# MoE phase: how many experts are dispatched singly before pairing begins, and how long the weight stream borrows buffers

A Trainium2 kernel in Tile, reviewed for correctness before it was run.

## The reference

~~~python
import math
import jax, jax.numpy as jnp
from jax import lax
import numpy as np
D_MODEL = 1024
BATCH = 1
SEQ = 256
DEPTH = 2
N_GROUPS = 4
GROUP_WIDTH = D_MODEL // N_GROUPS
MIX_WIDTH = N_GROUPS * GROUP_WIDTH
HEAD_DIM = 64
GROUP_HEADS = GROUP_WIDTH // HEAD_DIM
N_IN_SLICES = 10
ROPE_THETA = 10000.0
MOBA_BLOCK = 256
MOBA_TOPK = 3
MOBA_QCHUNK = 16
DILATED_CONFIGS = ((128, 1), (512, 4), (2048, 16))
GMLP_CHUNK = 128
GMLP_GROUPS = 4
CONV_WIDTH = 31
D_FF_DENSE = 2816
N_EXPERTS = 8
TOP_K = 2
D_FF_EXPERT = 3584
MOE_ROW_BLOCK = 256
N_DENSE_LAYERS = (DEPTH + 1) // 2
N_MOE_LAYERS = DEPTH // 2
NORM_EPS = 1e-6
NEG_INF = -1e30
ATTN_SCALE = HEAD_DIM ** -0.5
kernel_name = 'hybrid_moba_dilated_gmlp_conformer_moe_block'
def rmsnorm(x, g):
    xf = x.astype(jnp.float32)
    y = xf * lax.rsqrt(jnp.mean(xf * xf, axis=-1, keepdims=True) + NORM_EPS)
    return (y * g.astype(jnp.float32)).astype(x.dtype)
def layernorm(x):
    xf = x.astype(jnp.float32)
    mu = jnp.mean(xf, axis=-1, keepdims=True)
    var = jnp.mean(jnp.square(xf - mu), axis=-1, keepdims=True)
    return ((xf - mu) * lax.rsqrt(var + NORM_EPS)).astype(x.dtype)
def rope(x, positions):
    half = HEAD_DIM // 2
    inv_freq = jnp.power(ROPE_THETA, -jnp.arange(half, dtype=jnp.float32) / half)
    ang = positions.astype(jnp.float32)[..., None] * inv_freq
    cos = jnp.cos(ang)[:, :, None, :]
    sin = jnp.sin(ang)[:, :, None, :]
    x1 = x[..., :half].astype(jnp.float32)
    x2 = x[..., half:].astype(jnp.float32)
    return jnp.concatenate([x1 * cos - x2 * sin, x2 * cos + x1 * sin], axis=-1).astype(x.dtype)
def swiglu(x, w_gate, w_up, w_down):
    return (jax.nn.silu(x @ w_gate) * (x @ w_up)) @ w_down
def moba_attention(q, k, v):
    B, S, H, D = q.shape
    s_pad = -(-S // MOBA_BLOCK) * MOBA_BLOCK
    n_blk = s_pad // MOBA_BLOCK
    pad = ((0, 0), (0, s_pad - S), (0, 0), (0, 0))
    q, k, v = (jnp.pad(t, pad).transpose(0, 2, 1, 3) for t in (q, k, v))
    kb = k.reshape(B, H, n_blk, MOBA_BLOCK, D)
    vb = v.reshape(B, H, n_blk, MOBA_BLOCK, D)
    k_mean = jnp.mean(kb.astype(jnp.float32), axis=3)
    gate = jnp.einsum('bhsd,bhnd->bhsn', q.astype(jnp.float32), k_mean)
    q_blk = jnp.arange(s_pad) // MOBA_BLOCK
    past = jnp.arange(n_blk)[None, :] < q_blk[:, None]
    gate = jnp.where(past, gate, NEG_INF)
    n_sel = min(MOBA_TOPK, n_blk)
    _, sel = lax.top_k(gate, n_sel)
    sel_ok = sel < q_blk[:, None]
    n_chunks = s_pad // MOBA_QCHUNK
    def to_chunks(t):
        return jnp.moveaxis(t.reshape(B, H, n_chunks, MOBA_QCHUNK, *t.shape[3:]), 2, 0)
    b_idx = jnp.arange(B)[:, None, None, None]
    h_idx = jnp.arange(H)[None, :, None, None]
    key_off = jnp.arange(MOBA_BLOCK)
    q_off = jnp.arange(MOBA_QCHUNK)
    def chunk(args):
        qc, selc, okc, start = args
        blk = start // MOBA_BLOCK
        k_own = lax.dynamic_index_in_dim(kb, blk, axis=2, keepdims=False)
        v_own = lax.dynamic_index_in_dim(vb, blk, axis=2, keepdims=False)
        causal = (blk * MOBA_BLOCK + key_off)[None, :] <= (start + q_off)[:, None]
        s_own = jnp.einsum('bhqd,bhkd->bhqk', qc, k_own).astype(jnp.float32) * ATTN_SCALE
        s_own = jnp.where(causal, s_own, NEG_INF)
        k_g = kb[b_idx, h_idx, selc]
        v_g = vb[b_idx, h_idx, selc]
        s_sel = jnp.einsum('bhqd,bhqnkd->bhqnk', qc, k_g).astype(jnp.float32) * ATTN_SCALE
        s_sel = jnp.where(okc[..., None], s_sel, NEG_INF).reshape(B, H, MOBA_QCHUNK, n_sel * MOBA_BLOCK)
        p = jax.nn.softmax(jnp.concatenate([s_own, s_sel], axis=-1), axis=-1)
        p_own = p[..., :MOBA_BLOCK]
        p_sel = p[..., MOBA_BLOCK:].reshape(B, H, MOBA_QCHUNK, n_sel, MOBA_BLOCK)
        return (jnp.einsum('bhqk,bhkd->bhqd', p_own, v_own)
                + jnp.einsum('bhqnk,bhqnkd->bhqd', p_sel, v_g))
    starts = jnp.arange(n_chunks, dtype=jnp.int32) * MOBA_QCHUNK
    out = lax.map(chunk, (to_chunks(q), to_chunks(sel), to_chunks(sel_ok), starts))
    out = jnp.moveaxis(out, 0, 2).reshape(B, H, s_pad, D)[:, :, :S]
    return out.transpose(0, 2, 1, 3).astype(q.dtype)
def strided_window_attention(q, k, v, span, dil):
    B, S, H, D = q.shape
    L = S // dil
    blk = span
    l_pad = -(-L // blk) * blk
    nb = l_pad // blk
    def sub(t):
        t = t.reshape(B, L, dil, H, D).transpose(0, 2, 3, 1, 4)
        t = jnp.pad(t, ((0, 0), (0, 0), (0, 0), (0, l_pad - L), (0, 0)))
        return t.reshape(B, dil, H, nb, blk, D)
    def band_keys(t):
        prev = jnp.pad(t, ((0, 0), (0, 0), (0, 0), (1, 0), (0, 0), (0, 0)))[:, :, :, :-1]
        return jnp.concatenate([prev, t], axis=4)
    qs = sub(q)
    k_span = band_keys(sub(k))
    v_span = band_keys(sub(v))
    qi = jnp.arange(blk)[:, None]
    kj = jnp.arange(2 * blk)[None, :]
    rel = blk + qi - kj
    band = (rel >= 0) & (rel <= span)
    not_first = jnp.arange(nb)[:, None, None] > 0
    mask = band[None] & (not_first | (kj >= blk)[None])
    s = jnp.einsum('bghnqd,bghnkd->bghnqk', qs, k_span).astype(jnp.float32) * ATTN_SCALE
    s = jnp.where(mask, s, NEG_INF)
    m = jnp.max(s, axis=-1, keepdims=True)
    p = jnp.exp(s - m)
    den = jnp.sum(p, axis=-1, keepdims=True)
    o = jnp.einsum('bghnqk,bghnkd->bghnqd', p, v_span) / den
    lse = (m + jnp.log(den))[..., 0]
    o = o.reshape(B, dil, H, l_pad, D)[:, :, :, :L].transpose(0, 3, 1, 2, 4).reshape(B, S, H, D)
    lse = lse.reshape(B, dil, H, l_pad)[..., :L].transpose(0, 3, 1, 2).reshape(B, S, H)
    return o, lse
def dilated_attention(q, k, v):
    outs, lses = zip(*[strided_window_attention(q, k, v, w // d, d) for (w, d) in DILATED_CONFIGS])
    o = jnp.stack(outs)
    wts = jax.nn.softmax(jnp.stack(lses), axis=0)
    return jnp.sum(wts[..., None] * o, axis=0).astype(q.dtype)
def spatial_gating(u, v, ws, b):
    B, S, C = v.shape
    n_chunk = S // GMLP_CHUNK
    vg = layernorm(v).reshape(B, n_chunk, GMLP_CHUNK, GMLP_GROUPS, C // GMLP_GROUPS)
    causal = jnp.tril(jnp.ones((GMLP_CHUNK, GMLP_CHUNK), dtype=bool))
    w = jnp.where(causal, ws, 0)
    z = jnp.einsum('gts,bnsgc->bntgc', w, vg) + b.T[:, :, None]
    return u * z.reshape(B, S, C)
def conv_module(a, g, conv_w, conv_b, ln_g, ln_b):
    x = a * jax.nn.sigmoid(g)
    C = x.shape[-1]
    y = lax.conv_general_dilated(x, conv_w[:, None, :], window_strides=(1,),
                                 padding=((CONV_WIDTH - 1, 0),),
                                 dimension_numbers=('NWC', 'WIO', 'NWC'),
                                 feature_group_count=C) + conv_b
    y = layernorm(y) * ln_g + ln_b
    return jax.nn.silu(y)
def hybrid_mixer(h, positions, w_in, w_out, group_g, gmlp_ws, gmlp_b,
                 conv_w, conv_b, conv_ln_g, conv_ln_b):
    B, S, _ = h.shape
    qa, ka, va, qb, kb, vb, u, vg, ga, gg = jnp.split(h @ w_in, N_IN_SLICES, axis=-1)
    def heads(t):
        return t.reshape(B, S, GROUP_HEADS, HEAD_DIM)
    o_a = moba_attention(rope(heads(qa), positions), rope(heads(ka), positions), heads(va))
    o_b = dilated_attention(rope(heads(qb), positions), rope(heads(kb), positions), heads(vb))
    o_c = spatial_gating(jax.nn.gelu(u), jax.nn.gelu(vg), gmlp_ws, gmlp_b)
    o_d = conv_module(ga, gg, conv_w, conv_b, conv_ln_g, conv_ln_b)
    mix = jnp.concatenate([o_a.reshape(B, S, GROUP_WIDTH), o_b.reshape(B, S, GROUP_WIDTH), o_c, o_d], axis=-1)
    mix = rmsnorm(mix.reshape(B, S, N_GROUPS, GROUP_WIDTH), group_g).reshape(B, S, MIX_WIDTH)
    return mix @ w_out
def moe_swiglu(h, router_w, router_b, w_gate, w_up, w_down):
    B, S, D = h.shape
    n_tok = B * S
    n_assign = n_tok * TOP_K
    xt = h.reshape(n_tok, D)
    logits = (xt @ router_w).astype(jnp.float32) + router_b.astype(jnp.float32)
    top_logit, top_idx = lax.top_k(logits, TOP_K)
    gates = jax.nn.softmax(top_logit, axis=-1).reshape(n_assign)
    expert = top_idx.reshape(n_assign)
    order = jnp.argsort(expert)
    e_sorted = expert[order]
    tok_sorted = order // TOP_K
    g_sorted = gates[order]
    counts = jnp.bincount(expert, length=N_EXPERTS)
    starts = jnp.cumsum(counts) - counts
    padded = (counts + MOE_ROW_BLOCK - 1) // MOE_ROW_BLOCK * MOE_ROW_BLOCK
    pad_end = jnp.cumsum(padded)
    pad_start = pad_end - padded
    dest = pad_start[e_sorted] + jnp.arange(n_assign) - starts[e_sorted]
    n_blocks = -(-n_assign // MOE_ROW_BLOCK) + N_EXPERTS
    rows = jnp.zeros((n_blocks * MOE_ROW_BLOCK, D), h.dtype).at[dest].set(xt[tok_sorted])
    block_expert = jnp.clip(jnp.searchsorted(pad_end, jnp.arange(n_blocks) * MOE_ROW_BLOCK, side='right'),
                            0, N_EXPERTS - 1)
    def run_block(args):
        xb, e = args
        return swiglu(xb, w_gate[e], w_up[e], w_down[e])
    out = lax.map(run_block, (rows.reshape(n_blocks, MOE_ROW_BLOCK, D), block_expert)).reshape(-1, D)
    y = jax.ops.segment_sum(out[dest] * g_sorted[:, None], tok_sorted, num_segments=n_tok)
    return y.reshape(B, S, D).astype(h.dtype)
def setup_inputs(seed: int = 0) -> dict:
    key = jax.random.key(seed)
    ks = jax.random.split(key, 26)
    def nrm(k, shape, scale):
        return jax.random.normal(k, shape, jnp.float32) * scale
    def gain(k, shape):
        return 1.0 + 0.05 * jax.random.normal(k, shape, jnp.float32)
    positions = (jax.random.randint(ks[2], (BATCH, 1), 0, 4096, dtype=jnp.int32)
                 + jnp.arange(SEQ, dtype=jnp.int32)[None, :])
    return {
        'x': nrm(ks[0], (BATCH, SEQ, D_MODEL), 1.0),
        'c': nrm(ks[1], (BATCH, D_MODEL), 1.0),
        'positions': positions,
        'ada_w': nrm(ks[3], (DEPTH, D_MODEL, 6 * D_MODEL), 0.5 * D_MODEL ** -0.5),
        'ada_b': nrm(ks[4], (DEPTH, 6 * D_MODEL), 0.02),
        'mix_pre_g': gain(ks[5], (DEPTH, D_MODEL)),
        'mix_post_g': gain(ks[6], (DEPTH, D_MODEL)),
        'ffn_pre_g': gain(ks[7], (DEPTH, D_MODEL)),
        'ffn_post_g': gain(ks[8], (DEPTH, D_MODEL)),
        'w_in': nrm(ks[9], (DEPTH, D_MODEL, N_IN_SLICES * GROUP_WIDTH), D_MODEL ** -0.5),
        'w_out': nrm(ks[10], (DEPTH, MIX_WIDTH, D_MODEL), MIX_WIDTH ** -0.5),
        'group_out_g': gain(ks[11], (DEPTH, N_GROUPS, GROUP_WIDTH)),
        'gmlp_ws': nrm(ks[12], (DEPTH, GMLP_GROUPS, GMLP_CHUNK, GMLP_CHUNK), GMLP_CHUNK ** -0.5),
        'gmlp_b': gain(ks[13], (DEPTH, GMLP_GROUPS, GMLP_CHUNK)),
        'conv_w': nrm(ks[14], (DEPTH, CONV_WIDTH, GROUP_WIDTH), CONV_WIDTH ** -0.5),
        'conv_b': nrm(ks[15], (DEPTH, GROUP_WIDTH), 0.02),
        'conv_ln_g': gain(ks[16], (DEPTH, GROUP_WIDTH)),
        'conv_ln_b': nrm(ks[17], (DEPTH, GROUP_WIDTH), 0.02),
        'ffn_w_gate': nrm(ks[18], (N_DENSE_LAYERS, D_MODEL, D_FF_DENSE), D_MODEL ** -0.5),
        'ffn_w_up': nrm(ks[19], (N_DENSE_LAYERS, D_MODEL, D_FF_DENSE), D_MODEL ** -0.5),
        'ffn_w_down': nrm(ks[20], (N_DENSE_LAYERS, D_FF_DENSE, D_MODEL), D_FF_DENSE ** -0.5),
        'router_w': nrm(ks[21], (N_MOE_LAYERS, D_MODEL, N_EXPERTS), D_MODEL ** -0.5),
        'router_b': nrm(ks[22], (N_MOE_LAYERS, N_EXPERTS), 0.01),
        'moe_w_gate': nrm(ks[23], (N_MOE_LAYERS, N_EXPERTS, D_MODEL, D_FF_EXPERT), D_MODEL ** -0.5),
        'moe_w_up': nrm(ks[24], (N_MOE_LAYERS, N_EXPERTS, D_MODEL, D_FF_EXPERT), D_MODEL ** -0.5),
        'moe_w_down': nrm(ks[25], (N_MOE_LAYERS, N_EXPERTS, D_FF_EXPERT, D_MODEL), D_FF_EXPERT ** -0.5),
    }
def reference(x, c, positions, ada_w, ada_b, mix_pre_g, mix_post_g, ffn_pre_g, ffn_post_g,
              w_in, w_out, group_out_g, gmlp_ws, gmlp_b, conv_w, conv_b, conv_ln_g, conv_ln_b,
              ffn_w_gate, ffn_w_up, ffn_w_down, router_w, router_b, moe_w_gate, moe_w_up, moe_w_down):
    c_act = jax.nn.silu(c)
    for layer in range(DEPTH):
        mod = c_act @ ada_w[layer] + ada_b[layer]
        sh_m, sc_m, gt_m, sh_f, sc_f, gt_f = (t[:, None, :] for t in jnp.split(mod, 6, axis=-1))
        h = rmsnorm(x, mix_pre_g[layer]) * (1 + sc_m) + sh_m
        y = hybrid_mixer(h, positions, w_in[layer], w_out[layer], group_out_g[layer],
                         gmlp_ws[layer], gmlp_b[layer], conv_w[layer], conv_b[layer],
                         conv_ln_g[layer], conv_ln_b[layer])
        x = x + gt_m * rmsnorm(y, mix_post_g[layer])
        h = rmsnorm(x, ffn_pre_g[layer]) * (1 + sc_f) + sh_f
        i = layer // 2
        if layer % 2 == 0:
            y = swiglu(h, ffn_w_gate[i], ffn_w_up[i], ffn_w_down[i])
        else:
            y = moe_swiglu(h, router_w[i], router_b[i], moe_w_gate[i], moe_w_up[i], moe_w_down[i])
        x = x + gt_f * rmsnorm(y, ffn_post_g[layer])
    return x
_drawn_inputs = setup_inputs
def setup_inputs(seed=0):
    import zlib
    import numpy as np
    out = dict(_drawn_inputs(seed))
    spreads = {}
    factors = {'gmlp_b': 14.602, 'conv_b': 3.048, 'conv_ln_g': 7.959, 'conv_ln_b': 31.28, 'router_b': 8.0}
    for name, (base, spread) in spreads.items():
        noise = np.random.default_rng([zlib.crc32(name.encode()), seed]).standard_normal(out[name].shape)
        drawn = base * np.exp(spread * noise) if base else spread * noise
        out[name] = __import__('jax').numpy.asarray(drawn.astype(out[name].dtype))
    for name, factor in factors.items():
        out[name] = (out[name] * factor).astype(out[name].dtype)
    return out
~~~

## The kernel before

This version passed the check below.

Parts that the change does not touch are left out, as marked.

~~~python
import math
from contextlib import ExitStack, contextmanager
from functools import partial
import numpy as _np
import concourse.bass as bass
import concourse.tile as tile
from concourse import mybir
from concourse._compat import with_exitstack
F = mybir.dt.float32
FR = mybir.dt.float32r
I32 = mybir.dt.int32
AF = mybir.ActivationFunctionType
OP = mybir.AluOpType
P = 128
D = 1024
S = 256
KC = D // P
NL = 2
EPS = 1e-6
HD = 64
NE = 8
FF = 2816
FE = 3584
CW = 31
UN = 2048
HU = UN // 2
RAW, RAW1, RAW2, RAW4 = 4, 1, 5, 1
HL = 6
HX, OVER = 4, 3
AHEAD = 2
R0, RND, RND2 = 2, 1, 4
ENDM, LATE = 18, 2
CAPS = (P, 64) * 4
NTH = (7, 0, 6, 1, 5, 2, 4, 3)
MAN = {mybir.EngineType.Pool}
SET = MAN | {mybir.EngineType.DVE, mybir.EngineType.Activation}
ALL = SET | {mybir.EngineType.PE}
BIG = 3.0e38
ADA_V = tuple((1, s) for s in (0, 1, 5, 3, 4))
VEC = {}
_o = 0
for _n, _w in (("c", KC), ("ada_b", NL * 6 * KC), ("mix_pre", NL * KC), ("ffn_pre", NL * KC),
               ("mix_post", NL * KC), ("ffn_post", NL * KC), ("group_g", NL * KC),
               ("conv_w", NL * 2 * CW), ("conv_b", NL * 2), ("gmlp_b", NL * 4), ("router", KC * NE),
               ("freq", 32)):
    VEC[_n] = (_o, _w)
    _o += _w
NV = _o
CON, CON2, CON3 = {}, {}, {}
for _c, _l in ((CON, (("ident", P), ("ones", P), ("upper", P), ("iota", P), ("before", NE * NE))),
               (CON2, (("tri", P), ("maskA", S), ("maskB", S))),
               (CON3, (("nth", NE),))):
    _o = 0
    for _n, _w in _l:
        _c[_n] = (_o, _w)
        _o += _w
    _c[None] = _o
NCON, NCON2, NCON3 = CON.pop(None), CON2.pop(None), CON3.pop(None)
ROWS = {}
_o = 0
for _n, _w in (("ln_g", NL * S), ("ln_b", NL * S)):
    ROWS[_n] = (_o, _w)
    _o += _w
NROW = _o
def fr(ap):
    return ap.bitcast(FR)
@with_exitstack
def kernel_body(ctx: ExitStack, tc: tile.TileContext, a: dict):
    nc = tc.nc
    V, A, G, T, SY = nc.vector, nc.scalar, nc.gpsimd, nc.tensor, nc.sync
    const = ctx.enter_context(tc.tile_pool(name="const", bufs=1))
    rawp = ctx.enter_context(tc.tile_pool(name="rawp", bufs=RAW))
    hip = ctx.enter_context(tc.tile_pool(name="hip", bufs=HL))
    lop = ctx.enter_context(tc.tile_pool(name="lop", bufs=HL))
    small = ctx.enter_context(tc.tile_pool(name="small", bufs=3))
    mmp = ctx.enter_context(tc.tile_pool(name="mmp", bufs=4, space=bass.MemoryType.PSUM))
    trp = ctx.enter_context(tc.tile_pool(name="trp", bufs=2, space=bass.MemoryType.PSUM))
    accp = ctx.enter_context(tc.tile_pool(name="accp", bufs=2, space=bass.MemoryType.PSUM))
    sqp = ctx.enter_context(tc.tile_pool(name="sqp", bufs=1))
    hTp = ctx.enter_context(tc.tile_pool(name="hTp", bufs=1))
    early = ExitStack()
    pre = early.enter_context(tc.tile_pool(name="pre", bufs=1))
    rawp1 = early.enter_context(tc.tile_pool(name="rawp1", bufs=RAW1))
    con = const.tile([P, NCON], F, name="con")
    con2 = pre.tile([P, NCON2], F, name="con2")
    vec = pre.tile([P, NV], F, name="vec")
    rows = pre.tile([P, NROW], F, name="rows")
    rbias = const.tile([P, NE], F, name="rbias")
    posi = const.tile([P, 2], I32, name="posi")
    x = const.tile([P, 2, D], F, name="x")
    gw = pre.tile([P, NL, 4, P], F, name="gw")
    half_ = const.tile([P, 4], F, name="half")
    G.memset(half_, -0.5)
    con3 = {}
    def cn(n):
        if n in CON3:
            o, w = CON3[n]
            return con3[0][:, o:o + w]
        o, w = CON[n] if n in CON else CON2[n]
        return (con if n in CON else con2)[:, o:o + w]
    def vc(n, i, w=KC):
        o = VEC[n][0] + i
        return vec[:, o:o + w]
    ident, ones = cn("ident"), cn("ones")
    def mm_t(name):
        return mmp.tile([P, 512], F, name=name, tag="mm")
    def tr_t(name):
        return trp.tile([P, 4, P], F, name=name, tag="tr")
    def acc_t(name):
        return accp.tile([P, 512], F, name=name, tag="acc")
    def raw_tile(pool):
        return pool.tile([P, UN], F, name="raw", tag="raw")
    def where(src):
        return src() if callable(src) else src
    ring = {"slots": [rawp] * RAW + [rawp1] * RAW1, "n": 0, "ready": [], "last": None}
    def slot():
        if ring.get("first"):
            return ring["first"].pop(0)
        ring["n"] += 1
        return ring["slots"][(ring["n"] - 1) % len(ring["slots"])]
    def load(src, pool=None):
        if ring["ready"]:
            return ring["ready"].pop(0)
        pool = pool or slot()
        t = pool() if callable(pool) else raw_tile(pool)
        src = where(src)
        with ExitStack() as s:
            if ring.get("first") and ring["last"]:
                s.enter_context(tc.issue_after(ring["last"].ins))
            ring["last"] = SY.dma_start(t, src)
        return t
    spill = {}
    def part(raw, i, later=None):
        if spill:
            hi, lo = spill["parts"][i]
        else:
            hi = hip.tile([P, HU], F, name="hi", tag="hi")
            lo = lop.tile([P, HU], F, name="lo", tag="lo")
        A.copy(fr(hi), raw[:, i * HU:(i + 1) * HU])
        def low():
            V.tensor_sub(fr(lo), raw[:, i * HU:(i + 1) * HU], hi)
        low() if later is None else later.append(low)
        return hi, lo
    def split(src):
        raw = load(src)
        return [part(raw, i) for i in range(2)]
    region = ExitStack()
    def order(engines):
        region.close()
        region.enter_context(tc.manual_schedule(engines=engines))
    done = []
    @contextmanager
    def behind():
        with ExitStack() as s:
            for ins in done:
                s.enter_context(tc.issue_after(ins.ins))
            yield
    units, whole = [], set()
    ahead = {"half": 0, "raw": None, "parts": {}, "taken": 0}
    def half(later=None):
        u, i = divmod(ahead["half"], 2)
        if u in whole:
            if i == 0:
                ahead["parts"][u] = load(units[u], ahead["whole"])
            ahead["half"] += 1
        elif u < len(units):
            if i == 0:
                ahead["raw"] = load(units[u], ahead.pop(u, None))
            ahead["parts"].setdefault(u, []).append(part(ahead["raw"], i, later))
            ahead["half"] += 1
    def take():
        u = ahead["taken"]
        ahead["taken"] += 1
        return ahead["parts"][u]
    def mms(todo):
        for ps, xh, xl, w, off, n, first, last in todo:
            hi, o = w[off // HU][0], off % HU
            T.matmul(ps, fr(xh), fr(hi[:, o:o + n]), start=first, stop=False)
            T.matmul(ps, fr(xl), fr(hi[:, o:o + n]), start=False, stop=False)
        for ps, xh, xl, w, off, n, first, last in todo:
            lo, o = w[off // HU][1], off % HU
            T.matmul(ps, fr(xh), fr(lo[:, o:o + n]), start=False, stop=last)
    def rsqrt(dst, ms, k, mul, add):
        t = small.tile([P, k], F, name="nt", tag="nt")
        if isinstance(mul, float):
            ins = V.tensor_scalar(t, ms, mul, add, op0=OP.mult, op1=OP.add)
        else:
            ins = V.scalar_tensor_tensor(t, ms, add, mul, op0=OP.add, op1=OP.add)
        G.tensor_tensor(dst, t, half_[:, :k], op=OP.pow)
        return ins
    aside = {"junk": lambda n: pre.tile([P, n], F, name="junk", tag="junk"),
             "diag": lambda shape: pre.tile(shape, F, name="diag", tag="diag", bufs=1),
             "gate": lambda: pre.tile([P, D], F, name="gate", tag="gate")}
    def meansq(dst, src, n, of):
        return A.activation(aside["junk"](n), src, AF.Square, scale=of ** -0.5, accum_out=dst)
    sil = pre.tile([P, KC], F, name="sil")
    sil32 = pre.tile([P, KC, 32], F, name="sil32")
    sc = pre.tile([P, 2, 2, 32], F, name="sc")
    mod = const.tile([P, NL, 6, KC], F, name="mod")
    def silu_c():
        V.tensor_scalar(sil, vc("c", 0), 0.5, None, op0=OP.mult)
        th = small.tile([P, KC], F, name="cth", bufs=1)
        A.activation(th, sil, AF.Tanh)
        V.scalar_tensor_tensor(sil, th, 1.0, sil, op0=OP.add, op1=OP.mult)
        V.tensor_copy(sil32, sil[:, :, None].to_broadcast([P, KC, 32]))
    def angles():
        with tc.tile_pool(name="ang", bufs=1) as angp:
            posf = angp.tile([P, 2], F, name="posf")
            V.tensor_copy(posf, posi)
            ang = angp.tile([P, 2, 32], F, name="ang")
            for b in range(2):
                V.tensor_scalar(ang[:, b, :], vc("freq", 0, 32), posf[:, b:b + 1], None, op0=OP.mult)
            MAGIC = 12582912.0
            C1 = 6.28125
            C2 = float(_np.float32(_np.round((2 * math.pi - C1) * 2 ** 22) / 2 ** 22))
            C3 = float(_np.float32(2 * math.pi - C1 - C2))
            for i, ph in enumerate((0.25, 0.0)):
                k = angp.tile([P, 2, 32], F, name=f"k{i}")
                V.tensor_scalar(k, ang, 1.0 / (2 * math.pi), ph, op0=OP.mult, op1=OP.add)
                V.tensor_scalar(k, k, MAGIC, None, op0=OP.add)
                V.tensor_scalar(k, k, MAGIC, None, op0=OP.subtract)
                r = angp.tile([P, 2, 32], F, name=f"r{i}")
                V.scalar_tensor_tensor(r, k, -C1, ang, op0=OP.mult, op1=OP.add)
                V.scalar_tensor_tensor(r, k, -C2, r, op0=OP.mult, op1=OP.add)
                V.scalar_tensor_tensor(r, k, -C3, r, op0=OP.mult, op1=OP.add)
                if i == 0:
                    V.tensor_scalar(r, r, math.pi / 2, None, op0=OP.add)
                V.tensor_scalar(r, r, 3.14159, -3.14159, op0=OP.min, op1=OP.max)
                A.activation(sc[:, i], r, AF.Sin)
    def ada_done(l, s, k0=0, w=KC):
        m = mod[:, l, s, k0:k0 + w]
# ... lines 232 to 237 left out
    def ada_v(l, ss):
        for s in ss:
            for u in range(4):
                raw = load(a["ada_w"][l, s, u])
                for j in range(2):
                    k = 2 * u + j
                    junk = spare["pool"].tile([P, D], F, name="ajunk", tag="ajunk", bufs=1)
# ... lines 245 to 249 left out
    def ada_first(s, n):
# ... lines 251 to 259 left out
        acc = sqp.tile([P, 512], F, name="afirst", tag="k4", bufs=2)
# ... lines 261 to 269 left out
    def ada_t(l, s, bank):
# ... lines 271 to 279 left out
        acc = sqp.tile([P, D], F, name="arow", tag="k4", bufs=2)
# ... lines 281 to 293 left out
    dram = ctx.enter_context(tc.tile_pool(name="dram", bufs=1, space=bass.MemoryType.DRAM))
    def gate_row(l, s):
        tp = tr_t("gps").rearrange("p a b -> p (a b)")[:KC, :P]
        T.transpose(tp, mod[:, l, s, :], ident)
        r = pre.tile([KC, P], F, name="grow", tag="grow")
        A.copy(r, tp)
        row = dram.tile([KC, P], F, name=f"gate{l}{s}")
        SY.dma_start(row, r)
        return row
    def prenorm(l, f):
        hT = [hTp.tile([P, KC, S], F, name=f"hT{i}", tag=f"hT{i}") for i in range(2)]
        xn = {}
        def scale(b):
            st = small.tile([P, 4], F, name="pst", tag="pst")
# ... lines 308 to 310 left out
            xn[b] = sqp.tile([P, D], F, name="xn", tag="k4", bufs=2)
# ... lines 312 to 315 left out
        def turn(b):
            hf = sqp.tile([P, KC, P], F, name="hfl", tag="k4", bufs=2)
# ... lines 318 to 333 left out
    def firstnorm(l, f):
        hT, _, _ = prenorm(l, f)
        at = {}
        def normed(xT):
            at[0] = xT
            xn = []
            for b in range(2):
                st = small.tile([P, 4], F, name="pst", tag="pst")
# ... lines 342 to 344 left out
                xn.append(sqp.tile([P, D], F, name="xn", tag="k4", bufs=2))
# ... lines 346 to 370 left out
    def postnorm(b, y, g, beside=lambda: None):
        st = small.tile([P, 4], F, name="qst", tag="qst")
        tt = sqp.tile([P, D], F, name="pnt", tag="k4", bufs=2)
# ... lines 374 to 404 left out
    def mixer(l, hT, pending, close, spare, opening=None):
        with ExitStack() as s:
            mp = s.enter_context(tc.tile_pool(name=f"mx{l}", bufs=1))
            m2 = s.enter_context(tc.tile_pool(name=f"mx2{l}", bufs=2))
            at = {}
            if opening:
                xT = mp.tile([P, KC, S], F, name="xT0", tag="mix")
            else:
                at["mix"] = mp.tile([P, 2, D], F, name="mix", tag="mix")
            qk = mp.tile([P, 2, 4, S], F, name="qk", tag="qk")
            qkT = [qk[:, i] for i in range(2)]
            ahead["whole"] = s.enter_context(tc.tile_pool(name=f"wo{l}", bufs=2))
            vs = mp.tile([P, 2, 512], F, name="vs")
            xp = mp.tile([P, 2, CW - 1 + S], F, name="xp")
# ... lines 419 to 430 left out
            def rope_a(i, b):
                t1 = m2.tile([P, 8, 2, 32], F, name="t1", tag="w5", bufs=3)
                t2 = m2.tile([P, 8, 2, 32], F, name="t2", tag="w5", bufs=3)
# ... lines 434 to 437 left out
                r = m2.tile([P, 8, 2, 32], F, name="roped", tag="w5", bufs=3)
# ... lines 439 to 447 left out
            def cin_a(b):
                tg = m2.tile([P, S], F, name="tg", tag="w2", bufs=4)
                A.activation(tg, ps[0, b][:, S:], AF.Tanh, scale=0.5)
                at["gl", b] = m2.tile([P, S], F, name="gl", tag="w2", bufs=4)
# ... lines 452 to 457 left out
            cy = [mp.tile([P, S], F, name=f"cy{h}") for h in range(2)]
# ... lines 459 to 468 left out
            def cout_a(b):
                if b == 0:
                    at["cst"] = mp.tile([P, 2, 6], F, name="cst")
                    at["cmv"] = mp.tile([P, 2, 2], F, name="cmv")
                    at["crs"] = mp.tile([P, 2], F, name="crs")
# ... lines 474 to 480 left out
                z = m2.tile([P, S], F, name="cz", tag="w2", bufs=4)
# ... lines 482 to 485 left out
                tz = m2.tile([P, S], F, name="tz", tag="w2", bufs=4)
# ... lines 487 to 490 left out
            def score(i, b, hs):
                nk = (b + 1) * P
                mask = cn("maskB" if i else "maskA")[:, S - nk:]
                if hs[0] == 0:
                    at["nm", i, b] = small.tile([P, 4], F, name="nm", tag="nm")
                    at["den", i, b] = small.tile([P, 8], F, name="den", tag="den", bufs=4)
                    at["pr", i, b] = mp.tile([P, 4, nk], F, name="pr", tag=f"pr{b}")
                nm, den, pr = at["nm", i, b], at["den", i, b], at["pr", i, b]
                for h in hs:
# ... lines 500 to 503 left out
                    s_ = m2.tile([P, S], F, name="s_", tag="w2", bufs=4)
# ... lines 505 to 508 left out
            def probs(i, b):
                pr = at["pr", i, b]
                pt = at["pt", i, b] = m2.tile([P, 4 * (b + 1), P], F, name="pt", tag=f"pt{b}", bufs=1)
# ... lines 512 to 528 left out
            def gmlp_a(b):
                if b == 0:
                    at["gst"] = mp.tile([P, 2, 6], F, name="gst")
                    at["gmv"] = mp.tile([P, 2, 2], F, name="gmv")
                    at["grs"] = mp.tile([P, 2], F, name="grs")
                    at["gel"] = mp.tile([P, 2, 512], F, name="gel")
                st, mv, rs, gel = at["gst"], at["gmv"], at["grs"], at["gel"]
                p = ps[3, b]
                sq = m2.tile([P, 512], F, name="gsq", tag="w5", bufs=3)
# ... lines 538 to 544 left out
            def gmlp_b(b):
                mv, rs, gel = at["gmv"], at["grs"], at["gel"]
                vn = m2.tile([P, S], F, name="vn", tag="w2", bufs=4)
# ... lines 548 to 552 left out
                zb = m2.tile([P, S], F, name="zb", tag="w2", bufs=4)
# ... lines 554 to 558 left out
            def group_a(g, b):
                st = small.tile([P, 2], F, name="mst", tag="mst")
# ... lines 561 to 564 left out
            def group_b(g, b):
                m = at["mix"][:, b, g * S:(g + 1) * S]
                if not mT:
                    mT[0] = mp.tile([P, KC, S], F, name="mT", tag="qk")
# ... lines 569 to 627 left out
            for j, (n, b, u) in enumerate(order0 if opening else order1):
# ... lines 629 to 632 left out
                if j == (3 if opening else 1):
                    pending()
                    if opening:
                        at["mix"] = mp.tile([P, 2, D], F, name="mix", tag="mix")
# ... lines 637 to 650 left out
    def dense(l, hT, pending, close, spare):
        with ExitStack() as s:
            fp = s.enter_context(tc.tile_pool(name="ffn", bufs=1))
            f2 = spare["pool"] = s.enter_context(tc.tile_pool(name="ffn2", bufs=2))
            aT = [fp.tile([P, FF // P, S], F, name=f"aT{i}") for i in range(2)]
# ... lines 656 to 658 left out
            spare["sil"] = fp.tile([P, D], F, name="silr")
# ... lines 660 to 687 left out
            def silu(i, n, b, p):
                res[i, b] = f2.tile([P, 512], F, name="g_", tag="g_", bufs=4)
# ... lines 690 to 739 left out
    lg = const.tile([P, 2, NE], F, name="lg")
    rx = const.tile([P, 2], F, name="rx")
    above = const.tile([P, 2, NE], F, name="above")
    sel = const.tile([P, 2, NE], F, name="sel")
    srx = const.tile([P, 2, NE], F, name="srx")
    rank = const.tile([P, 2, NE], F, name="rank")
    wr = const.tile([P, KC, NE], F, name="wr")
# ... lines 747 to 750 left out
    def router(l):
        ws = pre.tile([P, KC, NE], F, name="ws")
        cs = pre.tile([P, NE], F, name="cs")
# ... lines 754 to 760 left out
        psr["xt"] = hTp.tile([P, KC, S], F, name="xt", tag="hT1")
    def turnx(b):
        st = small.tile([P, 4], F, name="rst", tag="pst")
# ... lines 764 to 822 left out
    def moe(l):
        with ExitStack() as s:
            ep = s.enter_context(tc.tile_pool(name="moe", bufs=1))
            e2 = s.enter_context(tc.tile_pool(name="moe2", bufs=2))
            rp = s.enter_context(tc.tile_pool(name="route", bufs=1))
            pools = ("yp", 1), ("htp", 2), ("xp", 1), ("rawp3", 1), ("rawp4", RAW4), ("rawp2", RAW2), ("rawp5", 1)
            yp, htp, xp, rawp3, rawp4, rawp2, rawp5 = [
                s.enter_context(tc.tile_pool(name=n, bufs=k, reuse_waits="tile")) for n, k in pools]
            turns = [rawp] * R0 + [rawp2] * RAW2 + [rawp] * (RAW - R0 - 1) + [rawp4] * RAW4 + [rawp3, rawp, rawp5]
            some = [htp] * 2 + [lambda: xp.tile([P, UN], F, name="raw", tag="hT2")]
            first = turns + [yp] + some + [lambda: hTp.tile([P, UN], F, name="raw", tag="hT1")]
            ring.update(n=0, slots=turns, first=first + (turns + [yp] + some) * RND + (turns + some) * RND2)
            gax = ep.tile([P, 2, NE], F, name="gax")
            cnt = ep.tile([P, 1 + 2 * NE], I32, name="cnt")
            con3[0] = ep.tile([P, NCON3], F, name="con3")
            SY.dma_start(con3[0], a["con3"])
            at = ep.tile([P, 6, NE], F, name="at")
            beyond = ep.tile([P, 2, NE], F, name="beyond")
            m = rp.tile([P, 2], F, name="m")
            count, nth = above[:, 0], above[:, 1]
            aside["diag"] = lambda shape: e2.tile(shape, F, name="diag", tag="diag", bufs=1)
            def halves(b, n):
                if not ht:
                    ht.extend(htp.tile([P, 2, D], F, name=f"ht{i}", tag="raw") for i in range(2))
# ... lines 847 to 850 left out
            X = mybir.AxisListType.X
            bc = [P, NE, NE]
            def places():
                room = sqp.tile([P, D], F, name="places", tag="k4", bufs=2)
# ... lines 855 to 876 left out
            def weights():
                room = sqp.tile([P, D], F, name="places", tag="k4", bufs=2)
# ... lines 879 to 896 left out
            def rest():
                room = sqp.tile([P, D], F, name="places", tag="k4", bufs=2)
# ... lines 899 to 955 left out
            def space(name, k, bufs):
                return spill[name] if name in spill else e2.tile([P, k, P], F, name=name, tag=name, bufs=bufs)
            def dispatch(es, base):
                first = base or es[0] < HX
                J = len(es)
                K = 4 // J
# ... lines 962 to 975 left out
                for j, e in enumerate(es):
                    t = 0 if base else e % 2 if e < HX else j and 2 - (e - HX) // 2 % 2
                    xe.append((xp if t == 2 else hTp).tile([P, 2, KC, P], F, name="xT", tag=f"hT{t}"))
                def onehot(b):
# ... lines 980 to 998 left out
                def modulate(tp, q, engine):
                    fl = sqp.tile([P, 4, P], F, name="fl", tag="k4", bufs=2)
# ... lines 1001 to 1042 left out
                def back(j):
# ... lines 1044 to 1051 left out
                    gs[j] = e2.tile([P, 1], F, name="gs", tag="gs2" if base else "gs")
# ... lines 1053 to 1059 left out
            def scatter(acc, ohT, gs, fresh):
                if len(acc) == 1:
                    eo = [sqp.tile([P, 2, 512], F, name="eo", tag="k4", bufs=2)]
                    eo = [eo[0][:, j:j + 1] for j in range(2)]
                else:
                    eo = [sqp.tile([P, 2, 512], F, name=f"eo{j}", tag="k4", bufs=2) for j in range(2)]
                def add(b):
                    for n in range(2):
# ... lines 1068 to 1074 left out
                        if fresh and b == n == 0:
                            y.append(yp.tile([P, 2, D], F, name="y", tag="raw"))
# ... lines 1077 to 1082 left out
            def finish(acc, ohT, gs):
                eo = sqp.tile([P, 2, 512], F, name="eo", tag="k4", bufs=2)
# ... lines 1085 to 1087 left out
                st = [small.tile([P, 4], F, name="qst", tag="qst") for _ in range(2)]
# ... lines 1089 to 1115 left out
            def experts(base):
                NT = FE // 512
# ... lines 1118 to 1156 left out
                def silu(h):
                    if base:
                        h["act"] = sqp.tile([P, D], F, name="act", tag="k4", bufs=2)[:, :512]
                    else:
                        h["act"] = e2.tile([P, 512], F, name="act", tag="act", bufs=1)
# ... lines 1162 to 1226 left out
                for n in range(len(tiles) + 1):
                    if n < len(tiles):
# ... lines 1229 to 1232 left out
                        for m in range(2):
                            for u in range(2):
# ... lines 1235 to 1238 left out
                                step(unit("moe_gu", e, 2 * i + u, m), (up_plain if small_ else up)(e, i, m, u, h), follow,
                                     small_)
                        if e == HX - 1 and i < 4:
                            steps[-3][2].append((1, partial(halves, i // 2, i % 2)))
                        if i == NT - 3 and e != NE - 1:
                            d = {}
                            s0 = steps[-4][2]
                            if e + 1 < HX or (e + 1 - HX) % 2 == 0:
                                es = [e + 1] if e + 1 < HX else [e + 1, e + 2]
                                s0.append((1, lambda d=d, es=es: d.update(todo=start(*es)[0])))
                                for t in range(2 + 2 * len(es)):
# ... lines 1250 to 1252 left out
                    if n:
                        e, i = tiles[n - 1]
                        for u in range(2):
# ... lines 1256 to 1261 left out
                            step(unit("moe_dn", e, 2 * i + u), (down_plain if small_ else down)(e, i, u, hs[n - 1]), follow,
                                 small_)
                        if (e, i) == (OVER, 0):
                            cut = len(steps)
                steps[-10][2].insert(0, (1, lambda: sums(0)))
# ... lines 1267 to 1275 left out
            def overflow(srcs):
# ... lines 1277 to 1289 left out
                spill["parts"] = [(hip.tile([P, HU], F, name="hi", tag="hi"),
                                   lop.tile([P, HU], F, name="lo", tag="lo")) for _ in range(2)]
# ... lines 1292 to 1464 left out
def kernel(**inputs):
# ... lines 1466 to 1471 left out
    for name, v in _layout(inputs).items():
        arrays[f"in_{name}_dram"] = v
        aps[name] = nc.dram_tensor(f"in_{name}_dram", v.shape, _mybir.dt.from_np(v.dtype), kind="ExternalInput").ap()
    aps["out"] = nc.dram_tensor("out_0_dram", (S, D), _mybir.dt.float32, kind="ExternalOutput").ap()
# ... lines 1476 to 1480 left out
~~~

## The change

The change starts paired dispatch two experts earlier. Experts 0 and 1 are gathered alone, and experts 2 to 7 are gathered as [2,3], [4,5], [6,7] from the split activations held in `ht`. Those activations and the odd pair member's `xT` take over buffers that the weight stream borrows, so the borrowing rounds are shortened to match. The author wants less dispatch work, at the price of a shallower weight prefetch for some experts.

~~~diff
--- before.py
+++ after.py
@@ -25,11 +25,11 @@
 UN = 2048
 HU = UN // 2
 RAW, RAW1, RAW2, RAW4 = 4, 1, 5, 1
 HL = 6
-HX, OVER = 4, 3
+HX, OVER = 2, 3
 AHEAD = 2
-R0, RND, RND2 = 2, 1, 4
+R0, RND, RND2 = 2, 1, 0
 ENDM, LATE = 18, 2
 CAPS = (P, 64) * 4
 NTH = (7, 0, 6, 1, 5, 2, 4, 3)
 MAN = {mybir.EngineType.Pool}
~~~

## The check

The check is the build for the chip, then a run in the instruction-level simulator with its race detector on. The run must end, and the outputs must be finite and agree with the reference within bounds. The ways it can end:

A. it passes
B. a data race: two accesses to the same memory (SBUF, PSUM or DRAM) that nothing orders, a PSUM bank conflict among them
C. a semaphore race: a wait that different increments can meet, or an increment or clear that is not ordered with a wait and can change what the wait sees
D. deadlock or hang: instructions wait on each other for ever, whether the build finds the cycle, the simulator stops, or the run times out
E. NaN or inf turns up in an output or on the way
F. wrong values: finite, but they differ from the reference by more than the check allows
G. a read of memory that was never written or still holds another tile's data, or an access out of bounds
H. the build refuses the kernel: no space, an operand or instruction that the hardware rules do not allow, or a check of the builder such as low-precision accumulation
I. the chip stops the program with an error

## The review, before the run

**Borrowed buffers against the stream (greatest risk).**
- `turns` has 2+5+1+1+3 = 12 entries and `some` has 3. `first` was 17 + 16 + 4·15 = 93 loads and is now 17 + 16 = 33.
- The last borrowed slots are `yp` at load 29, `htp` at loads 30 and 31, and `xp`/`hT2` at load 32.
- Each tile position has four `moe_gu` steps plus two `moe_dn` steps of the previous tile. Step 32 therefore lies at e=0, i=5.
- `ht` is first written by `halves`, now at `e == HX - 1` = 1, i=0, around step 41. Code order in `htp` is loads 30 and 31, then `ht`. The margin is about nine steps.
- One more `RND2` round would end at load 47, past step 41, and the later `htp` loads would queue behind `ht`. Zero is the value that fits.
- These loads belong to expert 0. If it runs split, as its capacity of 128 suggests, each raw tile is released after `A.copy` and `V.tensor_sub`.
- The margin assumes few units are preloaded from the older ring.

**`xT` rotation.** With HX=2, `t` is 0, 1 for experts 0, 1, then 0, 2, 0, 1, 0, 2.
- [2,3] is dispatched at e=1, i=4. Expert 1 is reading `hT1`, `hT0` is finished by expert 0, and `hT2` was last used by load 32.
- [4,5] is dispatched at e=3. Expert 3 reads `hT2`, while `hT0` and `hT1` are free.
- [6,7] is dispatched at e=5. Expert 5 reads `hT1`, while `hT0` and `hT2` are free.
- No live tile is displaced.

**Pair boundaries.** `(e + 1 - HX) % 2 == 0` fires at e=1, 3, 5, so every expert from 2 to 7 is dispatched exactly once. All four `halves` calls (e=1, i=0..3) precede the pair dispatch at i=4, as they did at e=3 before.

**`yp` and `hT1`.** Their last stream uses are loads 29 and 16, both unchanged. They still precede `y` and expert 1's `xT`.

**Ring phase.** The removed 60 loads are five full turns of 12. `ring["n"]` therefore selects the same pool for every load from 93 on, including the loads around the overflow branch. Loads 32 to 91 lose the `issue_after` chain, which later loads never had. Slot waits still order each behind the earlier users of its slot.

**Overflow in the middle of a pair (least trusted).**
- `OVER` stays 3, so the cut after the down step of (3,0) now falls inside pair [2,3]. Before, it followed a single expert.
- Base dispatch takes `t = 0`, that is `hT0`. Expert 2's gate and up matmuls are finished there, and expert 4 takes it only at e=3, i=4. The occupant at the cut is the same as before.
- Expert 3 now sits in `hT2` instead of `hT1`. No visible line of the overflow path allocates `hT2`.
- `gs` uses `gs2` for base, and hi/lo come from `spill["parts"]`.
- The one-hot tiles go through `space`. If `back(1)` for expert 3 runs at the same place in its expert as a single's `back` did, the count of live tiles at the cut is unchanged. Those lines are left out, and one more one-hot tile held across the cut would show as a slot deadlock at build.
- `halves` used to straddle the cut. It now lies wholly before it, which is simpler.

**PSUM.** Expert 3 is odd with capacity 64 in both versions, so the accumulator banks held at the cut should be unchanged. Paired dispatch already ran for [4,5] and [6,7].

**Space, shapes, numerics.** No pool or tag is added, and the paired tile sizes were already in the maxima. The borrowed 2048-float raw tile matches `[P, 2, KC, P]`. Experts 2 and 3 now use the hi/lo gather that experts 4 to 7 passed with. The router is upstream and untouched.

**Races.** Tile adds the waits for the accesses that it sees, pairs of TensorE instructions apart, and no manual semaphore is involved.

Chances: A 0.76, B 0.01, C 0.01, D 0.11, E 0.01, F 0.03, G 0.02, H 0.04, I 0.01.

Forecast: A.

## The result

The version passed the check. It also gave the right result on a Trainium2 chip.

## An earlier try

An earlier version of this change deadlocked:

~~~text
DeadlockException: Deadlock detected!
Tile raw_5291 (needed by I-5292, InstDMACopy from kernel.py::130) is waiting for a slot of tag 'raw' (without tag= or offset=, a tile's tag is its name) of pool 'htp' (bufs=2); all of that tag's slots are held by ht0_5274, ht1_5275.
If the tiles on a line above must be live at the same time, raise bufs= for their tag or give some of them another tag.
  line 1476, in kernel: with _tile.TileContext(nc) as tc:
~~~

From that version to this one:

~~~diff
--- before.py
+++ after.py
@@ -22,19 +22,19 @@
 FF = 2816
 FE = 3584
 CW = 31
 UN = 2048
 HU = UN // 2
 RAW, RAW1, RAW2, RAW4 = 4, 1, 5, 1
 HL = 6
 HX, OVER = 2, 3
 AHEAD = 2
-R0, RND, RND2 = 2, 1, 2
+R0, RND, RND2 = 2, 1, 0
 ENDM, LATE = 18, 2
 CAPS = (P, 64) * 4
 NTH = (7, 0, 6, 1, 5, 2, 4, 3)
 MAN = {mybir.EngineType.Pool}
 SET = MAN | {mybir.EngineType.DVE, mybir.EngineType.Activation}
 ALL = SET | {mybir.EngineType.PE}
 BIG = 3.0e38
 ADA_V = tuple((1, s) for s in (0, 1, 5, 3, 4))
 VEC = {}
~~~

## Why

The riskiest thing in this change is the pool `htp`, which has `bufs=2`. It serves two users under one tag: borrowed weight loads (`some = [htp] * 2 + ...`) and the activation tiles `ht0` and `ht1` (`htp.tile([P, 2, D], F, name=f"ht{i}", tag="raw")`). A borrowed load that comes after `ht` in code order has to wait until `ht` is released.

Counting from zero, `turns` has 12 entries, so the first group of `first` has 12+1+3+1 = 17. One `RND` round adds 16, and each `RND2` round adds 15. With `RND2 = 0` the list ends at load 32, and the last `htp` loads are 30 and 31.

If `tiles` runs expert by expert, the first position adds four steps and each later one adds six. Position (1,0) is the eighth, so its gate and up steps are 40 to 43. `steps[-3]` puts the first `halves` call on step 41. By these counts loads 30 and 31 come before it.

The earlier try decides this. It differed only in `RND2 = 2`, which puts further `htp` loads at 45, 46, 60 and 61. The builder reported a `raw` tile of `htp` waiting while `ht0` and `ht1` held both slots. In code order the holders come first and the waiting load later. Tiles of one tag are first written in code order, and the tile numbers agree.

By the description of the change, `ht` feeds the pairs, the last of which, [6,7], is dispatched at e=5, i=4; the lines that read it are left out. So the load waits for `ht` to be released, and `ht` waits for dispatches that stand behind work needing that load or later ones. This second half is inferred, since the message names only the waiter and the holders. It also does not say which of the four loads was stuck.

The version before kept the order with `HX = 4`: `halves` began at step 125, and the last `htp` loads were 90 and 91. Moving `HX` to 2 brings `halves` 84 steps earlier. Cutting the rounds too little was the small slip that broke it.

The `xT` rotation also holds. `e % 2 if e < HX else j and 2 - (e - HX) // 2 % 2` gives 0, 1, 0, 2, 0, 1, 0, 2. Pair [2,3] takes `hT0` after expert 0 and `hT2` after load 32. Pair [4,5] takes `hT0` after expert 2 and `hT1` after expert 1. Pair [6,7] takes `hT0` after expert 4 and `hT2` after expert 3. A rotation that gave expert 5 `hT2` would have to wait for the slot of expert 3, which is still running when [4,5] is dispatched (not run).

The test `(e + 1 - HX) % 2 == 0` fires at e = 1, 3 and 5, so experts 2 to 7 are each dispatched once. The four `halves` calls sit at i = 0 to 3 of expert 1, before the dispatch at i = 4.

`OVER` stayed 3, so the cut at `if (e, i) == (OVER, 0):` now falls inside pair [2,3]. The build and the run accepted it. Whether the check's inputs take the overflow path is not shown, so its values there are not settled. Also open are the number of units preloaded before `ring.update`, the real lead of a load over its step, and whether one `RND2` round would build (not run).

## On a chip

The result states that this version also ran correctly on a Trainium2 chip, so correctness on that run is not open. What no pass shows is whether the shallower prefetch pays: the Trainium skill's DMA page gives HBM latency of 0.2 µs on average but 2 µs at high load, and no timing is shown here.

## The review in hindsight

The forecast was right. The deciding step was setting the last borrowed `htp` loads, 30 and 31, against the first write of `ht` near step 41. It also said that with another round "the later `htp` loads would queue behind `ht`". The earlier try failed in that form with two rounds: a `raw` tile waiting in `htp`, both slots held by `ht0` and `ht1`.

One step rests on a loose comparison: "Zero is the value that fits." It compares load numbers with step numbers as if a load were issued at its own step. Loads can be issued ahead of their steps. A single round, with `htp` loads at 45 and 46, was not run. The review does name the preload as an assumption.

The place it called least trusted, the overflow cut inside a pair, caused no failure. Its argument there about the one-hot tiles was marked as resting on lines left out, which was fair.

## What to carry to other kernels

When a pool's slots are lent to a stream before a long-lived tile of the same tag takes them, count the last borrowed use and the first write of that tile in code order. Recount whenever either moves. Here moving the tile earlier while cutting the lending too little deadlocked the build, and cutting it further passed. Compare positions in the code, not only load numbers with step numbers, because a prefetch shifts one against the other.
